# A change to a kernel

A Trainium2 kernel in raw Bass. Each change is traced through the code before it is run; then its result is given, and at the end why.

## The inputs

From the reference program:

~~~python
D_MODEL = 1024
BATCH = 1
SEQ = 512
DEPTH = 1
GRID_W = 64
CTX_LEN = 256
N_MIXERS = 2
N_A_LAYERS = (DEPTH + N_MIXERS - 1) // N_MIXERS
N_B_LAYERS = DEPTH // N_MIXERS
POOL_WINDOWS = (2, 4, 8, 16)
POOL_GROUPS = 4
POOL_GROUP_DIM = D_MODEL // POOL_GROUPS
NA_HEADS = 16
NA_HEAD_DIM = D_MODEL // NA_HEADS
WIN_H = 8
WIN_W = 16
COL_BAND = 2 * WIN_W
D_FF = 2816
CONV_W = 3
ADA_CHUNKS = 6
EPS = 1e-6
NEG_INF = -1e30
DEPTH_2 = 2
N_GDN_LAYERS = (DEPTH_2 + N_MIXERS - 1) // N_MIXERS
N_GLA_LAYERS = DEPTH_2 // N_MIXERS
CHUNK = 64
CONV_K = 4
GDN_HEADS = 8
GDN_DK = 128
GDN_DV = 256
GDN_KEY = GDN_HEADS * GDN_DK
GDN_VAL = GDN_HEADS * GDN_DV
GDN_QKV = 2 * GDN_KEY + GDN_VAL
GDN_IN = GDN_QKV + GDN_VAL + 2 * GDN_HEADS
GLA_HEADS = 4
GLA_DK = 128
GLA_DV = 256
GLA_KEY = GLA_HEADS * GLA_DK
GLA_VAL = GLA_HEADS * GLA_DV
GLA_RANK = 16
GLA_GATE_NORM = 16.0
GLA_IN = 2 * GLA_KEY + 2 * GLA_VAL + GLA_RANK
DEEP_ALPHA = (2.0 * DEPTH_2) ** 0.25
LN_EPS = 1e-5
RMS_EPS = 1e-6
def setup_inputs(seed=0):
    out = dict(first_inputs(seed))
    for name, value in second_inputs(seed + 1).items():
        if name != "x":
            out[name + "_2"] = value
    return out
def setup_inputs(seed=0):
    import zlib
    import numpy as np
    out = dict(_drawn_inputs(seed))
    spreads = {}
    factors = {'mix_pre_g': 3.259,
     'mix_post_g': 3.391,
     'ffn_pre_g': 2.707,
     'ffn_post_g': 3.387,
     'ffn_conv_b': 6.656,
     'gdn_norm_w_2': 8.0,
     'gla_b_gk_2': 6.773,
     'gla_norm_w_2': 8.0}
    for name, (base, spread) in spreads.items():
        noise = np.random.default_rng([zlib.crc32(name.encode()), seed]).standard_normal(out[name].shape)
        drawn = base * np.exp(spread * noise) if base else spread * noise
        out[name] = __import__('jax').numpy.asarray(drawn.astype(out[name].dtype))
    for name, factor in factors.items():
        out[name] = (out[name] * factor).astype(out[name].dtype)
    return out
~~~

## The kernel

This version passes the check below. Parts that the changes do not touch are left out, as marked.

~~~python
import concourse.bass as bass
from concourse import mybir
from concourse.alu_op_type import AluOpType as ALU
from contextlib import ExitStack
P = 128
T, D = 512, 1024
TT, KD = T // P, D // P
DFF = 2816
FC = DFF // P
POOL_GROUPS, POOL_WINDOWS = 4, (2, 4, 8, 16)
GDIM = D // POOL_GROUPS
BAND = P + 16
H, DK, DV = 8, 128, 256
# ... lines 14 to 45 left out
def build(nc, a, out, debug=None):
# ... lines 47 to 81 left out
    pool_scale_row = at("pool_scale_row", PH, [D])
# ... lines 83 to 91 left out
    pool_w = at("pool_w", PH + 32 * KB, [POOL_GROUPS, GDIM // P, GDIM])
# ... lines 93 to 98 left out
    SH1, SC1, SH2, SC2, PRE1, PRE2 = range(6)
# ... lines 100 to 110 left out
    val = at("val", PH, [TT, H, DV])
    qkt = at("qkt", PH + 32 * KB, [2, H, T])
    attn = at("attn", PH + 64 * KB, [TT, H, P])
    neg = at("neg", PH + 80 * KB, [TT, H, P])
    kdec = at("kdec", PH + 80 * KB, [TT, H, P])
    state = at("state", PH + 96 * KB, [H, DV])
# ... lines 117 to 161 left out
    with ExitStack() as ctx:
        ps = ctx.enter_context(nc.psum_tensor("ps", [P, 8, 512], f32))
        made = {}
        def S(name):
            if name not in made:
                made[name] = ctx.enter_context(nc.semaphore(name))
            return made[name]
# ... lines 169 to 179 left out
        def tok(i):
            return slice(i * P, (i + 1) * P)
# ... lines 182 to 207 left out
        def _(sp):
            def unit(u, src):
                slot, view = src
                sp.dma_start(raw[:, slot, :].rearrange("p (k n) -> p k n", k=view.shape[1]), view)\
# ... lines 212 to 223 left out
            w_lout = a["gla_w_out_2"][0].rearrange("(u k p) n -> u p k n", p=P, k=2)
            def ada_unit(u):
                if u >= ADA_SLOTS:
                    sp.wait_ge(S("ada_used"), u - ADA_SLOTS + 1)
                sp.dma_start(ada[:, u % ADA_SLOTS], ada_v[u // 4, u % 4]).then_inc(ada_full[u % ADA_SLOTS], 16)
            sp.dma_start(rows[0:KD, 0, :], a["c"][0].rearrange("(k n) -> k n", n=P)).then_inc(S("rows_in"), 16)
# ... lines 230 to 235 stand in the diff
            sp.dma_start(pool_w[:, 2:4], a["pool_w"][0][2:4].rearrange("g (k p) n -> p g k n", p=P)).then_inc(S("pool_in"), 16)
            for u in range(8, 12):
                ada_unit(u)
            unit(0, (0, w_up[0, 0]))
            for u in range(12, 20):
                ada_unit(u)
            sp.wait_ge(S("g2_zero"), 1)
            sp.dma_start(g2_acc[0:1, :], a["ada_b"][:, 5 * D:6 * D]).then_inc(S("g2_bias"), 16)
            unit(1, (1, w_up[1, 0]))
            for u in range(20, ADA):
                ada_unit(u)
            with sp.Fori(1, UP // 2) as i:
                for s in range(2):
                    sp.wait_ge(unit_split, i * 2 + s - 1)
                    unit(None, (s, one(w_up[s], i)))
            def stream(first, n, view):
                with sp.Fori(0, n // 2) as i:
                    for s in range(2):
                        sp.wait_ge(unit_split, first + i * 2 + s - 1)
                        unit(None, ((first + s) % 2, one(view, i * 2 + s)))
                if n % 2:
                    sp.wait_ge(unit_split, first + n - 2)
                    unit(None, ((first + n - 1) % 2, view[n - 1]))
            stream(U_DOWN, DOWN, w_down)
            def gin_unit(n):
                sp.wait_ge(unit_split, U_GIN + n - 1)
# ... lines 262 to 264 left out
            sp.wait_ge(S("neg_done"), 8)
            for b in range(4):
                sp.dma_start(row_order(diag_in[b]), diag_block(neg, b)).then_inc(S("diag_moved"), 16)
            sp.wait_ge(S("diag_moved"), 64)
            sp.dma_start(diag[:].rearrange("p r c -> p (r c)"), diag_in.rearrange("b q r c -> (b q) (r c)")).then_inc(S("diag_read"), 16)
            for n in range(8, 13):
                gin_unit(n)
            sp.wait_ge(S("diag_done"), 2 * 30 + 1)
            sp.dma_start(diag_out.rearrange("b q r c -> (b q) (r c)"), diag[:].rearrange("p r c -> p (r c)")).then_inc(S("diag_moved"), 16)
            sp.wait_ge(S("diag_moved"), 80)
            sp.wait_ge(S("tinv_zero"), 1)
            for b in range(4):
                sp.dma_start(diag_block(tinv, b), row_order(diag_out[b])).then_inc(S("diag_read"), 16)
            for n in range(13, 20):
                gin_unit(n)
            sp.wait_ge(S("sv_mm"), (TT - 1) * H)
            for tt in range(TT):
                sp.dma_start(xres[:, tt, :], x_spill[tt * P:(tt + 1) * P, :]).then_inc(S("x_in"), 16)
# ... lines 283 to 286 left out
            with sp.Fori(0, (LIN_V + LIN_GATE) // 2) as i:
                for s in range(2):
                    sp.wait_ge(unit_split, U_LIN + LIN_QK + i * 2 + s - 1)
                    unit(None, ((U_LIN + s) % 2, w_wide[ds(i, 1), s].rearrange("a p k n -> p (a k) n")))
            stream(U_LOUT, LOUT, w_lout)
            for tt in range(TT - 1):
                sp.wait_ge(S("ln2_done"), tt + 1)
                sp.dma_start(out[0, tt * P:(tt + 1) * P, :], xres[:, tt, :]).then_inc(S("out_written"), 16)
            for half in range(2):
                c = slice(half * 512, half * 512 + 512)
                sp.wait_ge(S("ln2_done"), TT + half)
                sp.dma_start(out[0, (TT - 1) * P:TT * P, c], xres[:, TT - 1, c]).then_inc(S("out_written"), 16)
            sp.wait_ge(S("out_written"), 16 * (TT + 1))
        @block.gpsimd
        def _(pool):
            nc.gpsimd.memset(ones[:], 1.0).then_inc(S("prepared"), 1)
            nc.gpsimd.memset(group_rows[:], 0.0).then_inc(S("prepared"), 1)
            nc.gpsimd.memset(one_col[:], 0.0).then_inc(S("prepared"), 1)
            nc.gpsimd.memset(gate_bias[:], 0.0).then_inc(S("prepared"), 1)
            pool.wait_ge(S("prepared"), 4)
            for c in range(4):
# ... lines 308 to 313 stand in the diff
                    part = slice(n, n + UNIT // 4)
                    rest = nc.gpsimd.tensor_tensor(lo[:, part], raw[:, s, part], hi[:, part].bitcast(f32), ALU.subtract)
                rest.then_inc(unit_split, 1)
            def low_pair(i, crossed=False):
                for s in range(2):
                    w = 1 - s if crossed else s
                    low(i * 2 + s, s, wh[:, w, :], wl[:, w, :])
            pool.wait_ge(S("mods_done"), 3)
# ... lines 322 to 341 left out
        def _(act):
# ... lines 343 to 394 left out
            cb = a["ffn_conv_b"][0].rearrange("(k n) -> k n", n=P)
# ... lines 396 to 398 left out
            act.dma_start(rows[nch:2 * nch, 2, :], cb).then_inc(S("rows_in"), 16)
# ... lines 400 to 409 left out
            for tt in range(TT):
                act.wait_ge(S("x_in"), 16 * TT)
# ... lines 412 to 416 left out
            for cb in range(KD):
                act.wait_ge(S("pool_mm"), POOL_GROUPS + cb + 1)
                act.wait_ge(S("cols_done"), 4)
                nc.scalar.activation(pooled[:, cb, :], ps[:, 4 + cb % 4, :], ACT.Copy).then_inc(S("pooled_done"), 1)
            act.wait_ge(S("mods_done"), 2)
            act.wait_ge(S("pooled_done"), KD)
            for cb in range(KD):
                nc.scalar.activation(pooled[:, cb, :], pooled[:, cb, :], ACT.Copy, scale=mod_cols[:, SC1, cb:cb + 1])\
                    .then_inc(S("pooled_done"), 1)
            def norm_square(what, tt):
                act.wait_ge(S("y_mm") if what == "y" else S("x1_done"), tt + 1)
# ... lines 428 to 431 left out
            def norm_scale(tt):
                act.wait_ge(S("inverse_done"), 2 + NORM_ORDER.index(("u", tt)))
                act.wait_ge(S("pool_mm"), POOL_GROUPS + KD)
# ... lines 435 to 463 left out
            act.wait_ge(S("mods_done"), 5)
# ... lines 465 to 473 left out
            act.wait_ge(S("y_mm"), TT)
            row(post2_row[:], a["ffn_post_g"][0], "alog_in")
            def conv_middle(i, s, sub):
                chunk = i * 2 + sub + s * FC
# ... lines 478 to 482 left out
                act.wait_ge(S("cols_done"), 3)
                nc.scalar.activation(conv_out[:, s, sub, :], ps[:, 2 * s + sub, :], ACT.Identity,
                                     scale=conv_taps[:, 0, ds(chunk + 2 * FC, 1)],
                                     bias=conv_taps[:, 1, ds(chunk + 2 * FC, 1)]).then_inc(S("conv_mid"), 1)
# ... lines 487 to 531 left out
            def conv_first(n, sub):
                piece = 2 * n + sub
                if sub == 0:
                    act.wait_ge(S("qkv_half"), n + 1)
                else:
                    act.wait_ge(w_used, U_GIN + n + 1)
                if n >= 9:
                    act.wait_ge(S("v_turned"), 2 * (n - 8))
                act.wait_ge(S("conv_silu"), max(piece - 1, 0))
                act.wait_ge(S("cols_done"), 3)
                ch = (8, 0, 16)[min(n // 4, 2)] + 2 * (n % 4 if n < 8 else n - 8) + sub
                nc.scalar.activation(conv_v[:, sub, :], ps[:, piece_bank(piece), :], ACT.Copy,
                                     scale=gdn_taps[:, 3, ch:ch + 1]).then_inc(S("tap3"), 1)
            def silu(n, sub):
                act.wait_ge(S("qkv_conv"), 2 * n + sub + 1)
                dst = qkt[:, 1 - n // 4, 2 * (n % 4) + sub, :] if n < 8 else conv_v[:, sub, :]
                nc.scalar.activation(dst, conv_v[:, sub, :], ACT.Silu).then_inc(S("conv_silu"), 1)
            def square(n):
                act.wait_ge(S("conv_silu"), 2 * n + 2)
                nc.scalar.activation(squares[:, n], qkt[:, 1 - n // 4, 2 * (n % 4):2 * (n % 4) + 2, :], ACT.Square).then_inc(S("sq_done"), 1)
# ... lines 552 to 554 left out
            def decay(i):
                act.wait_ge(S("dec_diff"), 2 * i + 2)
                nc.scalar.activation(attn[:, i], attn[:, i], ACT.Exp).then_inc(S("dec_exp"), 1)
# ... lines 558 to 567 left out
            conv_first(0, 0)
# ... lines 569 to 576 left out
            conv_first(0, 1)
# ... lines 578 to 580 left out
            conv_first(1, 0)
# ... lines 582 to 586 left out
            def second(n):
                conv_first(n, 1)
                high_gin(n + 2)
                silu(n, 1)
            def first(n):
                conv_first(n, 0)
# ... lines 593 to 623 left out
            conv_first(11, 0)
# ... lines 625 to 628 left out
            conv_first(12, 0)
# ... lines 630 to 633 left out
            conv_first(13, 0)
            silu(13, 0)
            for i in (2, 3):
                prod_copy(i, 5)
            second(13)
            conv_first(14, 0)
            for i in (2, 3):
                prod_copy(i, 6)
            silu(14, 0)
# ... lines 643 to 655 stand in the diff
                first_output(h)
            high_gin(17)
            def new_values(n):
                act.wait_ge(S("sv_mm"), n - H + 1)
                nc.scalar.activation(val[:, n // H, n % H, :], ps[:, 2 + n % 2, 0:DV], ACT.Copy, scale=scal[:, VSC, n // H, n % H:n % H + 1])\
                    .then_inc(S("vn_done"), 1)
            def output_copy(n):
                act.wait_ge(S("o_mm"), n + 1)
                if n // H < TT - 1:
                    act.wait_ge(S("kv_mm"), n + 1)
                nc.scalar.activation(val[:, n // H, n % H, :], ps[:, 4 + n % 2, DV:2 * DV], ACT.Copy).then_inc(S("o_copied"), 1)
            def output_square(n):
                act.wait_ge(S("o_joined"), n - H + 1)
                square_sum(junk_o[:], val[:, n // H, n % H, :], coef[:, 0, n // H, n % H:n % H + 1])
# ... lines 670 to 677 left out
            def output_scale(h):
                act.wait_ge(S("coef_done"), 1)
                for tt in range(TT):
                    sc = nc.scalar.activation(val[:, tt, h, :], val[:, tt, h, :], ACT.Copy, scale=coef[:, 3, tt, h:h + 1])
# ... lines 682 to 788 left out
        def _(v):
# ... lines 790 to 811 left out
            V.tensor_copy(bgk_norm[:], ps[:, 6, KD:KD + LH + DV // P]).then_inc(S("cols_done"), 1)
            V.tensor_copy(conv_taps[:].rearrange("p a n -> p (a n)"), ps[:, 7, 16:16 + 8 * FC]).then_inc(S("cols_done"), 1)
            V.tensor_copy(gdn_taps[:].rearrange("p a n -> p (a n)"), ps[:, 7, 16 + 8 * FC:16 + 8 * FC + P]).then_inc(S("cols_done"), 1)
            v.wait_ge(S("rows_turned"), 1)
            V.tensor_copy(cond_cols[:].rearrange("p a k -> p (a k)"), ps[:, 6, 14:62]).then_inc(S("cols_done"), 1)
            v.wait_ge(S("cols_done"), 4)
            v.wait_ge(S("vec_mm"), 1)
            V.tensor_copy(pool_scale_row[:], bank2(2)).then_inc(S("vec_done"), 1)
            v.wait_ge(S("vec_mm"), 2)
            V.tensor_copy(post1_row[:], bank2(0)).then_inc(S("vec_done"), 1)
            def band_sums():
                for g in range(POOL_GROUPS):
                    v.wait_ge(S("pool_mm"), g + 1)
                    V.tensor_copy(band_sum[:, g, :], ps[:, 4 + g, :]).then_inc(S("cols_done"), 1)
            def ada_sum(j):
                v.wait_ge(S("ada_used"), 4 * j + 4)
                if j >= 2:
                    v.wait_ge(S("mod_mm"), j - 1)
                if j == 2:
                    v.wait_ge(S("post_in"), 32)
                    V.tensor_tensor(ada_part[:, j % 2, :], ps[:, j % 2, :], gate_bias[:, 0:512], ALU.add).then_inc(S("ada_summed"), 1)
                else:
                    if j == 4:
                        v.wait_ge(S("ada_summed"), 4)
                    V.tensor_copy(ada_part[:, j % 2, :], ps[:, j % 2, :]).then_inc(S("ada_summed"), 1)
            def mod_col(j, b, which, gain=None):
                v.wait_ge(S("mod_mm"), j + 1)
                out, bias = mod_cols[:, which, :], cond_cols[:, which, :]
                if gain is None:
# ... lines 841 to 847 stand in the diff
            def add_mixed(tt):
                y = bank2(4 + 2 * (tt % 2))
                V.scalar_tensor_tensor(y, y, stat[:, 1, tt:tt + 1], g1_row[:], ALU.mult, ALU.mult).then_inc(S("scaled"), 1)
                own("scaled")
                V.tensor_tensor(xres[:, tt, :], xres[:, tt, :], y, ALU.add).then_inc(S("x1_done"), 1)
            def turned_out(tt):
# ... lines 854 to 858 left out
            ada_sum(0)
            mod_col(0, 2, SH1)
            def scale_weights(part):
                v.wait_ge(S("pool_in"), 32)
                v.wait_ge(S("vec_done"), 2)
                g = slice(2 * part, 2 * part + 2)
                V.tensor_tensor(pool_w[:, g], pool_w[:, g],
                                pool_scale_row[:].rearrange("p (g n) -> p g n", n=GDIM)[:, g].unsqueeze(2)
                                .broadcast_to([P, 2, GDIM // P, GDIM]), ALU.mult).then_inc(S("cols_done"), 1)
            ada_sum(1)
            mod_col(1, 3, SC1, PRE1)
# ... lines 870 to 882 stand in the diff
            add_mixed(0)
            norm("y", 1)
            add_mixed(1)
            norm("u", 0)
            norm("y", 2)
# ... lines 888 to 896 left out
            ada_sum(4)
# ... lines 898 to 901 left out
            v.wait_ge(S("mods_done"), 5)
# ... lines 903 to 913 left out
            def up_taps(i, s, sub):
                chunk = i * 2 + sub + s * FC
                src, dst = ps[:, 2 * s + sub, :], conv_out[:, s, sub, :]
                v.wait_ge(S("conv_mid"), i * 4 + 2 * s + sub + 1)
                V.scalar_tensor_tensor(dst[:, 1:T], src[:, 0:T - 1], conv_taps[:, 0, ds(chunk, 1)], dst[:, 1:T],
                                       ALU.mult, ALU.add).then_inc(S("conv_left"), 1)
                v.wait_ge(S("conv_left"), i * 4 + 2 * s + sub + 1)
                V.scalar_tensor_tensor(dst[:, 0:T - 1], src[:, 1:T], conv_taps[:, 1, ds(chunk, 1)], dst[:, 0:T - 1],
# ... lines 922 to 964 left out
            V.tensor_tensor(g2_row[:], bank2(6), post2_row[:], ALU.mult).then_inc(S("mods_done"), 1)
            with v.Fori(4, UP // 2 - 1) as i:
                taps_and_product(i)
            v.wait_ge(S("mods_done"), 6)
# ... lines 969 to 993 left out
            def taps(n, sub):
                piece = 2 * n + sub
                src, dst = ps[:, piece_bank(piece), :], conv_v[:, sub, :]
                ch = (8, 0, 16)[min(n // 4, 2)] + 2 * (n % 4 if n < 8 else n - 8) + sub
                v.wait_ge(S("tap3"), piece + 1)
                for j in (1, 2, 3):
                    if j > 1:
                        v.wait_ge(S("tap_mid"), piece * 2 + j - 1)
                    V.scalar_tensor_tensor(dst[:, j:T], src[:, 0:T - j], gdn_taps[:, 3 - j, ch:ch + 1], dst[:, j:T], ALU.mult, ALU.add)\
                        .then_inc(S("qkv_conv") if j == 3 else S("tap_mid"), 1)
# ... lines 1004 to 1051 left out
            def attention(c):
# ... lines 1053 to 1057 left out
                at_.then_inc(S("attn_done"), 1)
            def values(h, half):
# ... lines 1060 to 1062 left out
                V.tensor_tensor(val[:, 2 * half:2 * half + 2, h, :], ps[:, 3, :].rearrange("p (t n) -> p t n", n=DV),
                                scal[:, RKI, 2 * half:2 * half + 2, h:h + 1].broadcast_to([P, 2, DV]), ALU.mult).then_inc(S("val_done"), 1)
# ... lines 1065 to 1083 left out
            def keys_decayed(i):
                v.wait_ge(S("ktok_mm"), i + 1)
                V.tensor_tensor(kdec[:, i], bank2(4 + 2 * (i % 2)).rearrange("p (h n) -> p h n", n=P),
                                scal[:, KDS, i, :].unsqueeze(2).broadcast_to([P, H, P]), ALU.mult).then_inc(S("kdec_done"), 1)
            def solved_first(h, n):
                v.wait_ge(S("u_mm"), h + n)
                b, c = first_home(h)
                V.tensor_tensor(val[:, 0, h:h + n, :], ps[:, b, c.start:c.start + n * DV].rearrange("p (h n) -> p h n", n=DV),
                                scal[:, VSC, 0, h:h + n].unsqueeze(2).broadcast_to([P, n, DV]), ALU.mult).then_inc(S("u_done"), 1)
# ... lines 1093 to 1105 left out
            V.scalar_tensor_tensor(scal[:, GLOG], ba_tmp[:, 3], -1.0, alog_dt[:, 0, :].unsqueeze(1).broadcast_to([P, TT, H]),
                                   ALU.mult, ALU.mult).then_inc(S("glog_done"), 1)
            taps(0, 1)
# ... lines 1109 to 1111 left out
            taps(1, 0)
# ... lines 1113 to 1115 left out
            taps(1, 1)
            dec(2)
            dec(3)
            taps(2, 0)
            dec(4)
            dec(5)
            taps(2, 1)
# ... lines 1123 to 1128 left out
            taps(3, 0)
            negated(0)
            negated(1)
            taps(3, 1)
            negated(2)
            negated(3)
            taps(4, 0)
# ... lines 1136 to 1138 left out
            taps(4, 1)
            negated(5)
            negated(6)
            taps(5, 0)
            negated(7)
            taps(5, 1)
# ... lines 1145 to 1147 left out
            taps(6, 0)
            substitute(26, 22)
            taps(6, 1)
            substitute(21, 18)
            taps(7, 0)
            substitute(17, 14)
            taps(7, 1)
            attention(0)
            substitute(13, 12)
            taps(8, 0)
            substitute(11, 10)
            taps(8, 1)
# ... lines 1160 to 1163 left out
            taps(9, 0)
            substitute(9, 8)
            taps(9, 1)
# ... lines 1167 to 1172 left out
            taps(10, 0)
# ... lines 1174 to 1180 left out
            taps(10, 1)
# ... lines 1182 to 1188 left out
            taps(11, 0)
            taps(11, 1)
# ... lines 1191 to 1196 left out
            taps(12, 0)
            level_6(0)
            level_6(1)
            taps(12, 1)
# ... lines 1201 to 1206 left out
            taps(13, 0)
            taps(13, 1)
# ... lines 1209 to 1214 left out
            taps(14, 0)
            level_6(2)
            level_6(3)
            taps(14, 1)
            keys_decayed(2)
            solved_first(0, 2)
            values(6, 0)
            values(6, 1)
            solved_first(2, 2)
# ... lines 1224 to 1230 stand in the diff
                kv = ps[:, 6 + n % 2, 0:DV]
                if i == 0:
                    V.tensor_copy(state[:, h, :], kv).then_inc(S("s_done"), 1)
                else:
                    V.scalar_tensor_tensor(state[:, h, :], state[:, h, :], scal[:, GL, i, h:h + 1], kv, ALU.mult, ALU.add)\
                        .then_inc(S("s_done"), 1)
            def join_outputs(i, h):
                n = i * H + h
                v.wait_ge(S("o_copied"), n + 1)
                V.scalar_tensor_tensor(val[:, i, h, :], ps[:, 4 + n % 2, 0:DV], scal[:, KEG, i, h:h + 1], val[:, i, h, :], ALU.mult, ALU.add)\
                    .then_inc(S("o_joined"), 1)
            def rest_of(i, h):
                m = (i - 1) * H + h
# ... lines 1244 to 1251 stand in the diff
            new_state(0, 4)
            new_state(0, 5)
            solved_first(7, 1)
            for h in range(6, H):
                new_state(0, h)
            for n in range(H, TT * H + 2):
                if n < TT * H:
                    rest_of(n // H, n % H)
                if n - 2 >= H:
                    i, h = (n - 2) // H, (n - 2) % H
                    if i < TT - 1:
                        new_state(i, h)
# ... lines 1264 to 1279 left out
            def layer_norm(stage, name, summed, banks, split=None, halved=None):
# ... lines 1281 to 1310 left out
                v.wait_ge(S("x_in"), 32 * TT)
# ... lines 1312 to 1333 left out
            V.tensor_tensor(eg2[:].rearrange("p h (t c) -> p (h t) c", c=P), b_chunk[:, :, P - 1:P].broadcast_to([P, LH * TT, P]),
# ... lines 1335 to 1339 left out
            def merge(item):
                mask = (ident[:] if item == 0 else masks[:, item - 1, :]).bitcast(u32).unsqueeze(1).broadcast_to([P, TT, P])
# ... lines 1342 to 1349 left out
            for l in range(LEVELS):
# ... lines 1351 to 1354 left out
                mid = b4[:, :, 0, n - 1:n].broadcast_to([P, LH * T // (2 * n), n])
# ... lines 1356 to 1365 left out
            def gate_weight(j):
                v.wait_ge(S("lv_done"), TT * (LIN_V // 2 + j // 2 + 1))
                V.tensor_tensor(gg[:, :, j, :], gg[:, :, j, :], norm_w2[:].unsqueeze(1).broadcast_to([P, TT, DV]), ALU.mult)\
                    .then_inc(S("lgate_done"), 1)
            def gate_weight_pair(tt):
                v.wait_ge(S("lv_done"), TT * ((LIN_V + LIN_GATE) // 2 - 1) + tt + 1)
                V.tensor_tensor(gg[:, tt, LIN_GATE // 2:LIN_GATE, :], gg[:, tt, LIN_GATE // 2:LIN_GATE, :],
                                norm_w2[:].unsqueeze(1).broadcast_to([P, LIN_GATE // 2, DV]), ALU.mult).then_inc(S("lgate_done"), 1)
# ... lines 1374 to 1409 left out
        def _(pe):
            X = nc.tensor
            def turn(o, x, n=P):
                return X.transpose(o, x, ident[0:n, 0:n])
            def keep_busy(n, b):
                for _ in range(n):
                    X.matmul(ps[:, b, 0:256], ones[:, 0:1].broadcast_to([P, P]), group_rows[:, 0:1].broadcast_to([P, 256]),
# ... lines 1417 to 1425 left out
            def ada_unit(j, n):
                u = 4 * j + n
                pe.wait_ge(ada_full[u % ADA_SLOTS], 16 * (u // ADA_SLOTS + 1))
                if n == 0 and j >= 2:
                    pe.wait_ge(S("ada_summed"), j - 1)
                for b in range(2):
                    k = 2 * n + b
                    for half in range(2):
                        c = 32 * (2 * b + half)
                        mm = X.matmul(ps[c:c + 32, j % 2, :], c_col[:, k:k + 1].broadcast_to([P, 32]),
                                      ada[:, u % ADA_SLOTS, b, half * 512:half * 512 + 512], start=(n == 0), stop=(n == 3))
                mm.then_inc(S("ada_used"), 1)
            def mod_col(j, b, half):
                pe.wait_ge(S("ada_summed"), j + 1)
                for k in range(4):
                    n = 4 * half + k
                    for c in range(0, P, 32):
                        mm = X.matmul(ps[c:c + 32, b, n:n + 1], ada_part[:, j % 2, k * P + c:k * P + c + 32], group_rows[:, half:half + 1],
# ... lines 1444 to 1446 left out
            def mod_row(j, b):
                pe.wait_ge(S("ada_summed"), j + 1)
                for half in range(2):
                    mm = X.matmul(ps[:, b + half, :], group_rows[:, half:half + 1].broadcast_to([P, P]), ada_part[:, j % 2, :], start=True, stop=True)
                mm.then_inc(S("mod_mm"), 1)
            def pool_block(cb):
                if cb >= 4:
                    pe.wait_ge(S("pooled_done"), cb - 3)
                for tt in range(TT):
                    if cb == 0:
                        pe.wait_ge(S("xn_done"), tt + 1)
                    c0, nc_ = band_start(tt), band_cols(tt)
# ... lines 1459 to 1475 stand in the diff
                mm.then_inc(S("turned"), 1)
            def turn_normed(tt):
                pe.wait_ge(S("xn_done"), TT + tt + 1)
                if tt < 2:
                    pe.wait_ge(S("x1_done"), 3 + tt)
# ... lines 1481 to 1484 left out
            for r, b in ((0, 2), (32, 0)):
                for half in range(2):
                    mm = X.matmul(ps[:, b + half, :], ones[r:r + 1, 0:1].broadcast_to([1, P]), vec_rows[r:r + 1, half * 512:half * 512 + 512],
# ... lines 1488 to 1490 left out
            pe.wait_ge(S("cols_done"), 4)
            keep_busy(2, 4)
            pe.wait_ge(S("band_in"), 16)
            for g in range(POOL_GROUPS):
                for tt in range(TT):
                    c0, nc_ = band_start(tt), band_cols(tt)
                    mm = X.matmul(ps[:, 4 + g, c0:c0 + nc_], ones[:, 0:1].broadcast_to([P, P]), pool_band[:, g, tt, 0:nc_],
                                  start=(tt == 0), stop=(tt == TT - 1), skip_group_check=True)
                mm.then_inc(S("pool_mm"), 1)
            pe.wait_ge(S("vec_done"), 2)
            ada_unit(0, 0)
            ada_unit(0, 1)
            pe.wait_ge(S("cols_done"), 8)
            for cb in range(4):
                pool_block(cb)
            ada_unit(0, 2)
            ada_unit(0, 3)
            for cb in range(4, KD):
                pool_block(cb)
            mod_col(0, 2, 0)
            mod_col(0, 2, 1)
            for n in range(4):
                ada_unit(1, n)
            mod_col(1, 3, 0)
# ... lines 1515 to 1528 stand in the diff
            ada_unit(3, 1)
            ada_unit(3, 2)
            ada_unit(3, 3)
            turn_normed(0)
            pe.wait_ge(S("mods_done"), 3)
            mod_col(3, 2, 0)
            ada_unit(4, 0)
            ada_unit(4, 1)
            turn_normed(1)
            mod_col(3, 2, 1)
            ada_unit(4, 2)
            ada_unit(4, 3)
# ... lines 1541 to 1563 left out
            pe.wait_ge(S("mods_done"), 5)
# ... lines 1565 to 1569 left out
            for half in range(2):
                mm = X.matmul(ps[:, 6 + half, :], ones[:, 0:1].broadcast_to([P, P]), g2_acc[:, half * 512:half * 512 + 512], start=True, stop=True)
# ... lines 1572 to 1574 left out
            def down_unit(u0, n, lh, ll, ready, turn_done, banks_read=None, between=None):
# ... lines 1576 to 1582 left out
                for u in range(n - 2):
# ... lines 1584 to 1596 left out
                    elif u == 0 and between:
                        for tt in (0, 2, 1, 3):
                            if tt in between:
                                between[tt]()
# ... lines 1601 to 1671 left out
            def chunk(n, sub, *between, end=()):
                piece = 2 * n + sub
                if sub == 0:
                    pe.wait_ge(unit_split, U_GIN + n + 1)
                reused = piece - 3 if piece < 2 * GIN_QK else piece - 2
                if reused > 0:
                    pe.wait_ge(S("qkv_conv"), reused)
                mm = col_chunk(w_slot(U_GIN + n), sub, ps[:, piece_bank(piece), :],
                               lambda k: [step() for at_k, step in between if at_k == k])
                mm.then_inc(S("qkv_half") if sub == 0 else w_used, 1)
                for step in end:
                    step()
            def sums(n):
# ... lines 1685 to 1692 left out
                for u in range(first, last + 1):
                    j = (u - first) // 2
                    for sub in range(2):
                        c = 2 * (u % 2) + sub
                        mm = X.matmul(ps[32 * c:32 * c + 32, 6, :], one_col[:, 32 - j:64 - j], squares[:, u, sub, :],
                                      start=(j == 0), stop=(u + 2 > last))
                mm.then_inc(S("ss_mm"), 1)
            def turn_sums(n):
                pe.wait_ge(S("sums_copied"), n + 1)
                for tt in range(TT):
                    mm = turn(ps[:, 6, tok(tt)], sum_rows[:, tok(tt)])
                mm.then_inc(S("ss_mm"), 1)
            def gc_row(c):
# ... lines 1706 to 1710 left out
                for h in range(4 * g, 4 * g + 4):
                    mm = X.matmul(ps[:, cell_bank(c), (h % 4) * P:(h % 4 + 1) * P], scal[:, GLOG, i, h:h + 1].broadcast_to([P, P]), tri[:],
                                  start=True, stop=True)
                mm.then_inc(S("gcrow_mm"), 1)
            def keys_keys(c):
# ... lines 1716 to 1721 left out
                for h in range(4 * g, 4 * g + 4):
                    mm = X.matmul(ps[:, cell_bank(8 + c), (h % 4) * P:(h % 4 + 1) * P], qkt[:, 1, h, tok(i)], qkt[:, 1, h, tok(i)],
                                  start=True, stop=True)
                mm.then_inc(S("kk_mm"), 1)
            def keys_queries(c):
# ... lines 1727 to 1729 left out
                else:
                    pe.wait_ge(S("attn_done"), c - 2)
                pe.wait_ge(S("conv_silu"), 4 * g + 12)
                for h in range(4 * g, 4 * g + 4):
                    mm = X.matmul(ps[:, cell_bank(16 + c), (h % 4) * P:(h % 4 + 1) * P], qkt[:, 1, h, tok(i)], qkt[:, 0, h, tok(i)],
                                  start=True, stop=True)
                mm.then_inc(S("kq_mm"), 1)
            def turn_values(h, half):
# ... lines 1738 to 1740 left out
                for tt in (2 * half, 2 * half + 1):
                    for sub in range(2):
                        o = (tt % 2) * DV + sub * P
                        mm = turn(ps[:, 3, o:o + P], conv_v[:, sub, tok(tt)])
# ... lines 1745 to 1747 left out
            def level_first(i, level):
                if level == 5:
                    if i == 0:
                        pe.wait_ge(S("attn_done"), 8)
                    elif i == 1:
                        pe.wait_ge(S("mean_done"), 1 + 2 * TT + TT + 3)
                        pe.wait_ge(S("gc_exp"), 3)
                    else:
                        pe.wait_ge(S("kdec_done"), i - 1)
                n = 4 * (i // 2) + i % 2 + (3 if level == 6 else 1)
                pe.wait_ge(S("yt_done"), n)
                for h in range(H):
                    o = head2(4 + 2 * (i % 2), h)
                    if level == 6:
                        mm = X.matmul(o[64:128, 0:64], neg[0:64, i, h, 64:128], turned_inv[0:64, i % 2, h, 0:64], start=True, stop=True)
                    else:
                        for r in (slice(0, 64), slice(64, 128)):
                            k = slice(r.start, r.start + 32)
                            mm = X.matmul(o[r, 0:32], neg[k, i, h, r], turned_inv[k, i % 2, h, 0:32], start=True, stop=True)
                mm.then_inc(S("p1_mm"), 1)
            def level_second(i, level):
                n = 4 * (i // 2) + i % 2 + (3 if level == 6 else 1)
                pe.wait_ge(S("prod_done"), n)
                for h in range(H):
                    o = head2(4 + 2 * (i % 2), h)
                    if level == 6:
                        mm = X.matmul(o[0:64, 64:128], prods[i % 2][64:128, h, 0:64], tinv[64:128, i, h, 64:128], start=True, stop=True)
                    else:
                        for r in (slice(0, 64), slice(64, 128)):
                            m, n = slice(r.start, r.start + 32), slice(r.start + 32, r.stop)
                            mm = X.matmul(o[m, n], prods[i % 2][r, h, 0:32], tinv[r, i, h, n], start=True, stop=True)
                mm.then_inc(S("yy_mm"), 1)
            def turn_keys_of(i):
                pe.wait_ge(S("y_done"), 4 * (i // 2) + i % 2 + 3)
                for h in range(H):
                    mm = turn(head2(4 + 2 * (i % 2), h), qkt[:, 1, h, tok(i)])
                mm.then_inc(S("ktok_mm"), 1)
            def solve_first(h):
                b, c = first_home(h)
                pe.wait_ge(S("val_done"), 2 * h + 1 if h < H - 1 else 2 * H)
                pe.wait_ge(S("y_done"), 8)
                if 4 <= h < H - 1:
                    pe.wait_ge(S("kdec_done"), 3)
                X.matmul(ps[:, b, c], tinv[:, 0, h, :], val[:, 0, h, :], start=True, stop=True).then_inc(S("u_mm"), 1)
            def do(f, *args):
# ... lines 1793 to 1798 stand in the diff
                pe.wait_ge(S("glog_done"), 1)
                pe.wait_ge(S("masks_in"), 64)
                pe.wait_ge(S("prepared"), 1)
                X.matmul(ps[:, 7, 64:96], tri[:], glog, start=True, stop=True)
                X.matmul(ps[:, 7, 96:128], ones[:, 0:1].broadcast_to([P, P]), glog, start=True, stop=True).then_inc(S("gc_mm"), 1)
            chunk(1, 0, (3, gate_sums))
            chunk(1, 1, (3, do(gc_row, 0)), (6, do(gc_row, 1)))
            chunk(2, 0, (3, do(gc_row, 2)), (6, do(gc_row, 3)))
            chunk(2, 1, (3, do(gc_row, 4)), (4, do(sums, 0)), (6, do(gc_row, 5)), end=[do(turn_sums, 0)])
            chunk(3, 0, (3, do(gc_row, 6)), (6, do(gc_row, 7)))
            chunk(3, 1, (3, do(keys_keys, 0)), (6, do(keys_keys, 1)))
            chunk(4, 0, (3, do(keys_keys, 2)), (6, do(keys_keys, 3)))
            chunk(4, 1, (2, do(sums, 1)), (4, do(keys_keys, 4)), (6, do(turn_sums, 1)))
            chunk(5, 0, (3, do(keys_keys, 5)), (6, do(keys_keys, 6)))
            chunk(5, 1, (3, do(keys_keys, 7)))
            chunk(6, 0)
            chunk(6, 1)
            chunk(7, 0)
            chunk(7, 1)
            chunk(8, 0, (3, do(keys_queries, 0)), (6, do(keys_queries, 1)))
            chunk(8, 1, (3, do(keys_queries, 2)), end=[do(sums, 2)])
            chunk(9, 0, end=[do(turn_values, 0, 0)])
            chunk(9, 1, (3, do(turn_values, 0, 1)), (6, do(turn_sums, 2)), end=[do(keys_queries, 3)])
            chunk(10, 0, (3, do(keys_queries, 4)), (6, do(turn_values, 1, 0)), end=[do(turn_values, 1, 1)])
            chunk(10, 1, (3, do(keys_queries, 5)), (6, do(keys_queries, 6)), end=[do(keys_queries, 7)])
            chunk(11, 0, (6, do(turn_values, 2, 0)), end=[do(turn_values, 2, 1)])
            chunk(11, 1, (4, both(level_first, 0, 5)), end=[both(level_second, 0, 5)])
            chunk(12, 0, (6, do(turn_values, 3, 0)), end=[do(turn_values, 3, 1), both(level_first, 0, 6)])
            chunk(12, 1, (4, both(level_second, 0, 6)), end=[both(turn_keys_of, 0)])
            chunk(13, 0, (7, do(turn_values, 4, 0)), end=[do(turn_values, 4, 1)])
            chunk(13, 1, (4, both(level_first, 2, 5)), end=[both(level_second, 2, 5)])
# ... lines 1830 to 1836 stand in the diff
                    pe.wait_ge(S("qkv_conv"), 2 * (GIN_QK + GIN_V))
                else:
                    pe.wait_ge(S("r_done"), m - 1)
                pe.wait_ge(S("s_done"), m + 1)
                X.matmul(ps[:, m % 2, 0:DV], qkt[:, 1, h, tok(i)], state[:, h, :], start=True, stop=True).then_inc(S("ks_mm"), 1)
            def solve_state(n):
                i, h, m = n // H, n % H, n - H
                pe.wait_ge(S("r_done"), m + 1)
                if m < 2:
                    pe.wait_ge(S("u_done"), 5)
# ... lines 1847 to 1876 stand in the diff
            outputs(0, 4)
            outputs(0, 5)
            solve_first(7)
            for h in range(6, H):
                outputs(0, h)
            for n in range(H, TT * H + 2):
# ... lines 1883 to 1886 left out
                if n - 2 >= H:
                    outputs((n - 2) // H, (n - 2) % H)
            def token_unit(slot, j, midway=None):
                whk = wh[:, slot, :].rearrange("p (k n) -> p k n", n=2 * UC)
                wlk = wl[:, slot, :].rearrange("p (k n) -> p k n", n=2 * UC)
                for tt in range(TT):
# ... lines 1893 to 1896 left out
                    elif j % 2 == 0:
# ... lines 1898 to 1904 left out
                    elif j % 2:
                        mm.then_inc(S("lv_mm"), 1)
            def turn_outputs(h):
# ... lines 1908 to 1910 left out
                for k in range(2):
                    for tt in range(TT):
                        mm = turn(ps[:, 4 + 2 * (h % 2) + k, tok(tt)], val[:, tt, h, k * P:(k + 1) * P])
                mm.then_inc(S("og_turned"), 1)
            pe.wait_ge(S("r_done"), (TT - 1) * H)
            pe.wait_ge(S("vn_done"), (TT - 1) * H)
            for h in range(H):
                u = U_GIN + GIN_QK + GIN_V + h
                pe.wait_ge(unit_split, u + 1)
                for sub in range(2):
# ... lines 1921 to 1923 left out
                    between = (lambda k: turn_outputs(h) if k == KD // 2 else None) if sub == 1 else None
                    col_chunk(w_slot(u), sub, ps[:, p % 4, :], between).then_inc(w_used if sub else S("gate_half"), 1)
# ... lines 1926 to 1928 left out
            down_unit(U_GOUT, GOUT, lambda k, tt: ogt_h[:, k, tok(tt)], lambda k, tt: ogt_l[:, k, tok(tt)],
# ... lines 1930 to 1940 left out
            for h in range(LH):
                X.matmul(ps[:, 4 + h, :], gk_up[:, h * DK:(h + 1) * DK], gk_low[:], start=True, stop=True).then_inc(S("gk_mm"), 1)
# ... lines 1943 to 1956 left out
            for j in range(LIN_V + LIN_GATE):
# ... lines 1958 to 1968 left out
                for h in range(LH):
                    for tt in range(TT):
                        early, late = slice(tt * P, tt * P + 64), slice(tt * P + 64, (tt + 1) * P)
                        if j < LEVELS - 1:
                            for s in range(0, P, 32):
                                b32 = slice(tt * P + s, tt * P + s + 32)
                                mm = X.matmul(ps[s:s + 32, 4 + h, b32], (kg if j == 0 else zg)[:, h, b32], (qg if j == 0 else zg)[:, h, b32],
                                              start=True, stop=True)
                        elif j == LEVELS - 1:
                            for a in (tt * P, tt * P + 64):
                                s = a % P
                                mm = X.matmul(ps[s:s + 32, 4 + h, a + 32:a + 64], zg[:, h, a:a + 32], zg[:, h, a + 32:a + 64], start=True, stop=True)
                        else:
                            mm = X.matmul(ps[0:64, 4 + h, late], zg[:, h, early], zg[:, h, late], start=True, stop=True)
                mm.then_inc(S("lev_mm"), 1)
            for tt in range(TT - 1):
# ... lines 1985 to 1988 left out
                for h in range(LH):
                    n = tt * LH + h
                    X.matmul(ps[:, n // 2, (n % 2) * DV:(n % 2 + 1) * DV], kd_tok[:, h, tt, :], vg[:, tt, h, :], start=True, stop=True)\
# ... lines 1992 to 2058 left out
        for tt in range(TT):
# ... lines 2060 to 2078 left out
~~~

## The check

Each version is built for the chip and then run in the instruction-level simulator with its race detector on. The run must end, and the outputs must be finite and agree with the reference within bounds. A version can fail by a data race, a semaphore race, a deadlock, NaN or inf, wrong values, a read of memory that it has not written, or a refusal by the build. The simulator fills memory that was never written with NaN and refuses most reads of bytes that still belong to an earlier tile. The race detector takes semaphore waits and drains, with what follows from them, as order. Queue order serves between TensorE's matmuls and transposes, except in the row-tile case below; on another engine it does not order a compute instruction's write after an earlier compute instruction's read, whatever the distance. It also counts as data races, when nothing orders them, two engines on one PSUM bank and 32-partition quadrant, reads included; two matmuls from different row tiles of one tiling mode into one bank and quadrant; and two Pool instructions in which different Q7 cores both read or both write the same 16 partitions, the cores being counted from each operand's start partition. A wait on an engine's compute instruction covers its earlier compute instructions. Most reads of SBUF or PSUM bytes last written under another tensor's name are refused, padding included.

## Change 1, to the kernel above

~~~diff
--- before.py
+++ after.py
@@ -230,6 +230,7 @@
             sp.dma_start(ident[:], a["consts"][:, 0:P]).then_inc(S("ident_in"), 16)
             for tt in range(TT):
                 sp.dma_start(xres[:, tt, :], a["x"][0, tt * P:(tt + 1) * P, :]).then_inc(S("x_in"), 16)
+            sp.wait_ge(S("x_in"), 16 * 3)
             for u in range(8):
                 ada_unit(u)
             sp.dma_start(pool_w[:, 0:2], a["pool_w"][0][0:2].rearrange("g (k p) n -> p g k n", p=P)).then_inc(S("pool_in"), 16)
@@ -308,6 +309,10 @@
                 nc.gpsimd.memset(group_rows[32 * c:32 * c + 1, c % 2:c % 2 + 1], 1.0).then_inc(S("prepared"), 1)
             pool.wait_ge(S("prepared"), 8)
             nc.gpsimd.memset(one_col[:, 32:33], 1.0).then_inc(S("prepared"), 1)
+            pool.wait_ge(S("pool_in"), 32)
+            pool.wait_ge(S("vec_done"), 1)
+            nc.gpsimd.tensor_tensor(pool_w[:, 2:4], pool_w[:, 2:4], pool_scale_row[:].rearrange("p (g n) -> p g n", n=GDIM)[:, 2:4].unsqueeze(2)
+                                    .broadcast_to([P, 2, GDIM // P, GDIM]), ALU.mult).then_inc(S("pool_scaled"), 1)
             def low(u, s, hi, lo):
                 pool.wait_ge(hi_done, u + 1)
                 for n in range(0, UNIT, UNIT // 4):
@@ -643,13 +648,13 @@
             second(14)
             conv_first(15, 0)
             silu(15, 0)
-            conv_first(15, 1)
             def first_output(h):
                 act.wait_ge(S("o_mm"), h + 1)
                 square_sum(junk_o[:], ps[:, 4 + h % 2, 0:DV], coef[:, 0, 0, h:h + 1])
                 act.wait_ge(S("kv_mm"), h + 1)
                 nc.scalar.activation(val[:, 0, h, :], ps[:, 4 + h % 2, 0:DV], ACT.Copy).then_inc(S("o_copied"), 1)
             first_output(0)
+            conv_first(15, 1)
             first_output(1)
             silu(15, 1)
             for h in range(2, H):
@@ -841,7 +846,7 @@
                     V.tensor_tensor(out, ps[:, b, 0:KD], bias, ALU.add).then_inc(S("mods_done"), 1)
                 else:
                     V.scalar_tensor_tensor(out, ps[:, b, 0:KD], 1.0, bias, ALU.add, ALU.add).then_inc(S("cols_done"), 1)
-                    v.wait_ge(S("cols_done"), 9 if which == SC1 else 12)
+                    v.wait_ge(S("cols_done"), 9 if which == SC1 else 11)
                     V.tensor_tensor(out, out, cond_cols[:, gain, :], ALU.mult).then_inc(S("mods_done"), 1)
             def norm(what, tt):
                 inv_root(stat[:, 1 if what == "y" else 2, tt:tt + 1], D, EPS, TT + NORM_ORDER.index((what, tt)) + 1)
@@ -870,13 +875,13 @@
             v.wait_ge(S("mods_done"), 2)
             v.wait_ge(S("cols_done"), 8)
             for cb in range(KD):
-                if cb % 4 == 0:
-                    scale_weights(cb // 4)
+                if cb == 0:
+                    scale_weights(0)
                 v.wait_ge(S("pooled_done"), KD + cb + 1)
                 V.scalar_tensor_tensor(pooled[:, cb, :], band_sum[:, cb // 2, :], mod_cols[:, SH1, cb:cb + 1], pooled[:, cb, :],
                                        ALU.mult, ALU.add).then_inc(S("pooled_ready"), 1)
+            ada_sum(2)
             norm("y", 0)
-            ada_sum(2)
             v.wait_ge(S("mod_mm"), 3)
             V.tensor_tensor(g1_row[:], bank2(2), post1_row[:], ALU.mult).then_inc(S("mods_done"), 1)
             v.wait_ge(S("mods_done"), 3)
@@ -1224,7 +1229,6 @@
             taps(15, 0)
             solved_first(4, 2)
             solved_first(6, 1)
-            taps(15, 1)
             def new_state(i, h):
                 n = i * H + h
                 v.wait_ge(S("kv_mm"), n + 1)
@@ -1244,8 +1248,10 @@
                 v.wait_ge(S("ks_mm"), m + 1)
                 V.scalar_tensor_tensor(val[:, i, h, :], ps[:, m % 2, 0:DV], scal[:, KEG, i, h:h + 1], val[:, i, h, :],
                                        ALU.mult, ALU.subtract, reverse1=True).then_inc(S("r_done"), 1)
-            for h in range(3):
-                new_state(0, h)
+            new_state(0, 0)
+            taps(15, 1)
+            new_state(0, 1)
+            new_state(0, 2)
             values(7, 0)
             new_state(0, 3)
             values(7, 1)
@@ -1459,17 +1465,23 @@
                     mm = X.matmul(ps[:, 4 + cb % 4, c0:c0 + nc_], xn[:, tt, cb * P:(cb + 1) * P],
                                   pool_band[:, cb // 2, tt, 0:nc_], start=(tt == 0), stop=(tt == TT - 1), skip_group_check=True)
                 mm.then_inc(S("pool_mm"), 1)
-            def mixed(tt):
+            def mixed(tt, between=None):
                 if tt >= 2:
                     pe.wait_ge(S("x1_done"), tt - 1)
                 for g in range(POOL_GROUPS):
                     if tt == 0:
-                        pe.wait_ge(S("cols_done"), 10 + g // 2)
+                        if g < 2:
+                            pe.wait_ge(S("cols_done"), 10)
+                        else:
+                            pe.wait_ge(S("pool_scaled"), 1)
                         pe.wait_ge(S("pooled_ready"), 2 * g + 2)
                     for k in range(2):
                         mm = X.matmul(ps[:, 4 + 2 * (tt % 2) + g // 2, (g % 2) * GDIM:(g % 2 + 1) * GDIM],
                                       pooled[:, 2 * g + k, tt * P:(tt + 1) * P], pool_w[:, g, k, :], start=(k == 0), stop=(k == 1))
-                mm.then_inc(S("y_mm"), 1)
+                    if g == POOL_GROUPS - 1:
+                        mm.then_inc(S("y_mm"), 1)
+                    if between:
+                        between(g)
             def turn_tile(x, b):
                 for k in range(KD):
                     mm = turn(ps[:, b + k // 4, (k % 4) * P:(k % 4 + 1) * P], x[:, k * P:(k + 1) * P])
@@ -1515,14 +1527,12 @@
             mod_col(1, 3, 1)
             keep_busy(4, 0)
             pe.wait_ge(S("pooled_done"), KD)
-            mixed(0)
-            ada_unit(2, 0)
-            ada_unit(2, 1)
-            ada_unit(2, 2)
-            ada_unit(2, 3)
-            pe.wait_ge(S("mods_done"), 2)
-            mod_row(2, 2)
-            mixed(1)
+            mixed(0, lambda g: ada_unit(2, g))
+            def gate_row(g):
+                if g == 0:
+                    pe.wait_ge(S("mods_done"), 2)
+                    mod_row(2, 2)
+            mixed(1, gate_row)
             mixed(2)
             ada_unit(3, 0)
             mixed(3)
@@ -1793,6 +1803,28 @@
                 return lambda: f(*args)
             def both(f, i, *level):
                 return lambda: (f(i, *level), f(i + 1, *level))
+            def outputs(i, h):
+                n = i * H + h
+                if n < 2:
+                    pe.wait_ge(S("u_done"), 3 + n)
+                elif n - 2 < H:
+                    pe.wait_ge(S("o_copied"), n - 1)
+                else:
+                    pe.wait_ge(S("o_joined"), n - 1 - H)
+                o = ps[:, 4 + n % 2, :]
+                if i == 0:
+                    pe.wait_ge(S("u_done"), min(h // 2 + 1, 4) + h // (H - 1))
+                    pe.wait_ge(S("attn_done"), 8)
+                    X.matmul(o[:, 0:DV], attn[:, i, h, :], val[:, i, h, :], start=True, stop=True).then_inc(S("o_mm"), 1)
+                else:
+                    pe.wait_ge(S("vn_done"), n - H + 1)
+                    X.matmul(o[:, 0:DV], qkt[:, 0, h, tok(i)], state[:, h, :], start=True, stop=True)
+                    X.matmul(o[:, DV:2 * DV], attn[:, i, h, :], val[:, i, h, :], start=True, stop=True).then_inc(S("o_mm"), 1)
+                if i < TT - 1:
+                    if n >= 2:
+                        pe.wait_ge(S("s_done"), n - 1)
+                    pe.wait_ge(S("kdec_done"), i + 1)
+                    X.matmul(ps[:, 6 + n % 2, 0:DV], kdec[:, i, h, :], val[:, i, h, :], start=True, stop=True).then_inc(S("kv_mm"), 1)
             first_unit(U_GIN, 0, turn_x2, beta_gate, turn_gates)
             glog = scal[:, GLOG].rearrange("p t h -> p (t h)")
             def gate_sums():
@@ -1830,7 +1862,7 @@
             chunk(14, 0, (6, do(turn_values, 5, 0)), end=[do(turn_values, 5, 1), both(level_first, 2, 6)])
             chunk(14, 1, (4, both(level_second, 2, 6)), end=[do(turn_keys_of, 2)])
             chunk(15, 0, (4, both(solve_first, 0)), (6, do(turn_values, 6, 0)), end=[do(turn_values, 6, 1), both(solve_first, 2)])
-            chunk(15, 1, (3, both(solve_first, 4)), (6, do(solve_first, 6)))
+            chunk(15, 1, (2, both(solve_first, 4)), (4, do(solve_first, 6)), (7, do(outputs, 0, 0)))
             def read_state(n):
                 i, h, m = n // H, n % H, n - H
                 if m < 2:
@@ -1847,30 +1879,8 @@
                 else:
                     pe.wait_ge(S("vn_done"), m - 1)
                 X.matmul(ps[:, 2 + m % 2, 0:DV], tinv[:, i, h, :], val[:, i, h, :], start=True, stop=True).then_inc(S("sv_mm"), 1)
-            def outputs(i, h):
-                n = i * H + h
-                if n < 2:
-                    pe.wait_ge(S("u_done"), 3 + n)
-                elif n - 2 < H:
-                    pe.wait_ge(S("o_copied"), n - 1)
-                else:
-                    pe.wait_ge(S("o_joined"), n - 1 - H)
-                o = ps[:, 4 + n % 2, :]
-                if i == 0:
-                    pe.wait_ge(S("u_done"), min(h // 2 + 1, 4) + h // (H - 1))
-                    pe.wait_ge(S("attn_done"), 8)
-                    X.matmul(o[:, 0:DV], attn[:, i, h, :], val[:, i, h, :], start=True, stop=True).then_inc(S("o_mm"), 1)
-                else:
-                    pe.wait_ge(S("vn_done"), n - H + 1)
-                    X.matmul(o[:, 0:DV], qkt[:, 0, h, tok(i)], state[:, h, :], start=True, stop=True)
-                    X.matmul(o[:, DV:2 * DV], attn[:, i, h, :], val[:, i, h, :], start=True, stop=True).then_inc(S("o_mm"), 1)
-                if i < TT - 1:
-                    if n >= 2:
-                        pe.wait_ge(S("s_done"), n - 1)
-                    pe.wait_ge(S("kdec_done"), i + 1)
-                    X.matmul(ps[:, 6 + n % 2, 0:DV], kdec[:, i, h, :], val[:, i, h, :], start=True, stop=True).then_inc(S("kv_mm"), 1)
-            for h in range(3):
-                outputs(0, h)
+            outputs(0, 1)
+            outputs(0, 2)
             turn_values(7, 0)
             outputs(0, 3)
             turn_values(7, 1)
~~~

### Trace

1. The hunks, in order.
- SP: a new `sp.wait_ge(S("x_in"), 16 * 3)` after the four x loads into `xres`, before the ada loads.
- Pool: a `tensor_tensor` scales `pool_w[:, 2:4]` by `pool_scale_row`, increments new `pool_scaled`, and waits on `pool_in` and `vec_done`.
- ACT: `conv_first(15, 1)` moves after `first_output(0)` (`tap3`, `coef`, `val`, `o_copied`).
- Vector: the `cols_done` target for the second gain goes from 12 to 11.
- Vector: only `scale_weights(0)` remains; `ada_sum(2)` precedes `norm("y", 0)`.
- Vector: `taps(15, 1)` moves after `new_state(0, 0)`.
- PE: `mixed` gets a callback and a `pool_scaled` wait; `y_mm` is incremented at g=3.
- PE: `ada_unit(2, g)` runs inside `mixed(0)`, `mod_row(2, 2)` inside `mixed(1)`.
- PE: `outputs` is defined earlier, and `outputs(0, 0)` runs inside `chunk(15, 1)` at k=7.

2. The SP wait. `for tt in range(TT): sp.dma_start(xres[:, tt, :], ...).then_inc(S("x_in"), 16)` issues DMAs for tt=0,1,2,3 with no wait between them. The semaphore ends this phase at 64. The new wait asks for 48 while all four are already issued. Which increments can bring it to 48? Possibly DMAs 0, 1 and 2, but equally 0, 1 and 3, or 1, 2 and 3, or partial increments of all four. The Trainium skill's page "DMA: Bandwidth & Descriptors" says completion is not FIFO per issuing engine, and that DMAs in flight sharing one semaphore can fill each other's count. Nothing printed orders DMA 3 behind this wait.

3. Does a full-count reading rescue it? The count is 48 of 64, so the wait is not for the total. The printed consumer on ACT waits `act.wait_ge(S("x_in"), 16 * TT)` in every trip, which is 64, and thus unambiguous. Other printed shared DMA waits are also totals of what is issued, among them `pool_in` 32 of two, and `diag_moved` 64 of four, then 80 after the fifth. No data is read on the strength of the 48, so there is no data race. The wait itself can still be met by different increments, which is the semaphore race the check names. It holds on every schedule, because all four are issued before the wait.

4. Pool multiply. `pool_w[:, 2:4]` arrives by the second `pool_in` DMA; `pool.wait_ge(S("pool_in"), 32)` is the total of the two. `pool_scale_row` is written by the first `vec_done` increment, `V.tensor_copy(pool_scale_row[:], bank2(2))`, and the wait is for 1. All operands are in SBUF, so GpSimd may use them. Vector's `scale_weights(0)` touches groups 0 and 1 only. Input and output cover the same partitions, so each Q7 core stays on its own sixteen. Does this hang? `vec_done` needs PE's vector matmuls, which need `ones` and row loads; the `ones` memset precedes it on Pool. The DMAs ahead of `pool_in` on SP need only x completion and `ada_used`; ADA_SLOTS is in lines left out. No cycle is visible.

5. `cols_done` counts. Four initial copies give 4, four band sums give 8, the SC1 operation gives 9, `scale_weights(0)` gives 10, and the SC2 operation then gives 11. The target 11 agrees. In `mixed(0)`, g=0,1 waits for 10, and g=2,3 waits `pool_scaled` 1 before its `pool_w[:, g]` read. Pooled inputs wait `pooled_ready` 2, 4, 6, 8. These agree.

6. `ada_unit(2, g)` in `mixed(0)`. The first unit waits `ada_summed` 1 and writes bank 0 after Vector has copied j=0. `mixed(0)` writes banks 4 and 5. On Vector, `ada_sum(2)` now waits `ada_used` 12. PE reaches unit (2,3) after the g=3 matmul, whose waits (`pooled_ready` 8) come from Vector instructions before `ada_sum(2)`. There is no cycle. `ada_part[:, 0]` is guarded by `mod_mm` 1.

7. `gate_row`. In `mixed(1)` at g=0, `mod_row(2, 2)` waits `mods_done` 2, which follows Vector's last read of bank 3, then `ada_summed` 3, produced by `ada_sum(2)`, which does not need `mixed(1)`. It writes banks 2 and 3, while `mixed(1)` owns 6 and 7, so no accumulation group is cut. The `y_mm` increment sits on `mm` of g=3, before the callback, and covers the earlier groups by TensorE's program order.

8. The last chunk. PE at k=2 solves heads 4 and 5, at k=4 head 6, at k=7 `outputs(0, 0)`. That needs `u_done` 3, `attn_done` 8 and `kdec_done` 1. Vector produces `u_done` as 1, 2, 3, 4 through `solved_first(0,2)`, `(2,2)`, `(4,2)`, `(6,1)`, all before `new_state(0, 0)`. The last needs `u_mm` 7, issued at k=4. So `kv_mm` 1 arrives with no help from `taps(15, 1)`.

9. The ACT side. After `silu(15, 0)`, `first_output(0)` waits `o_mm` 1 and `kv_mm` 1, both from k=7. `conv_first(15, 1)` then waits `w_used` for the finished chunk and `conv_silu` 30, already 31. Vector goes `new_state(0, 0)`, then `taps(15, 1)` on `tap3` 32, so `qkv_conv` reaches 32 and `silu(15, 1)` follows `first_output(1)`. `outputs(0, 1)` waits `u_done` 4, and `outputs(0, 2)` waits `o_copied` 1. There is no cycle. The new outputs write banks 4 and 6 while the chunk accumulates into `piece_bank(31)`, whose definition is left out, as are `first_home` and the address of `junk_o`. The printed lines show no clash.

10. Weighing. The reorderings, the new Pool multiply and the count of 11 close on printed lines. The wait for 48 among four outstanding DMA increments does not, and it is met early, on every schedule. The values and the end of the run should be unaffected. The forecast is a semaphore race on `x_in`. The remaining doubt is whether the detector treats one queue's DMA increments as ordered, which the Trainium skill denies.

Verdict before the run: it fails with a semaphore race (chance of passing: 12 in 100).

### Result

The version failed with a semaphore race.

~~~text
SemaphoreRace: SP (I-156) waits for semaphore $113 x_in >= 48, which can be met by SP (I-151) (incremented it to 16), SP (I-152) (incremented it to 32), SP (I-153) (incremented it to 48) and also by SP (I-152) (incremented it to 32), SP (I-153) (incremented it to 48), SP (I-154) (incremented it to 64): on hardware the wait may pass after either.
~~~

## Trying a fix

Steps 2 and 3 found it: the message's `x_in >= 48` on SP (I-156) is met without I-151 or without I-154. One repair is to count every outstanding increment; asking for 64 also keeps the ada loads behind x, without holding back the fourth load's issue. No other printed wait repeats this.

~~~diff
--- before.py
+++ after.py
@@ -231,5 +231,5 @@
             for tt in range(TT):
                 sp.dma_start(xres[:, tt, :], a["x"][0, tt * P:(tt + 1) * P, :]).then_inc(S("x_in"), 16)
-            sp.wait_ge(S("x_in"), 16 * 3)
+            sp.wait_ge(S("x_in"), 16 * TT)
             for u in range(8):
                 ada_unit(u)
~~~

With four loads issued, 64 is reached only by all four, and the second loading of `xres` is issued by SP after this wait, so no other increment can meet it. No load depends on what follows, so no cycle is added. The remaining risk is a fault the first one hid, likely in the earlier `outputs(0, 0)` through addresses or banks set on left-out lines; the printed counts close. Chance of passing: 84 in 100.

The patched version passed the check.

The run confirms that the race on `x_in` is gone and that no second fault appears with the rest of the change kept; the patched version was not run on a chip. The patch cures the wait and gives up one overlap: the ada loads no longer start while any x load is outstanding. The forecast's risk in `outputs(0, 0)` rested on left-out lines and did not show. No run tested a hunk alone.

## Why change 1 failed

The deciding rule comes from the message and from the Trainium skill's page "DMA: Bandwidth & Descriptors": completion is not FIFO per issuing engine, so, of loads in flight together on one semaphore, a count below their total names no particular loads.

On a chip the wait could indeed pass with a load unfinished. By the printed code this would harm nothing: before the change no wait stood here and the kernel passed, a wait that passes early orders no less than none, and the printed ACT consumer waits for the total.

The trace in hindsight. The forecast was right, by the right cause. Step 2 decided it, and step 3 separated it from a data race. Step 10 overstates one point: the wait is not "met early, on every schedule"; on every schedule it can be met by different increments. Its doubt, whether the detector takes one queue's DMA increments as ordered, is settled: it does not. The pass of the patched version also clears, in the simulator, the points that rested on left-out lines: ADA_SLOTS in step 4, and `piece_bank`, `first_home` and `junk_o` in step 9.

To carry over. When a change adds or alters a wait on a semaphore shared by several DMAs, look at each increment that its target does not count: unless that increment is ordered after the wait, or after the increments that the wait counts, different sets of them can meet the target, even when all come from one queue.
